# A change to a kernel

A Trainium2 kernel in Tile for eight cores. Each change is traced through the code before it is run; then its result is given, and at the end why.

## The inputs

From the reference program:

~~~python
D_MODEL = 2048
BATCH = 1
SEQ = 256
DEPTH = 1
CHUNK = 64
RET_WIDTH = D_MODEL // 2
ATT_WIDTH = D_MODEL - RET_WIDTH
RET_HEADS = 8
ATT_HEADS = 8
RET_HEAD_DIM = RET_WIDTH // RET_HEADS
ATT_HEAD_DIM = ATT_WIDTH // ATT_HEADS
MIX_WIDTH = RET_WIDTH + ATT_WIDTH
IN_WIDTH = 4 * RET_WIDTH + 3 * ATT_WIDTH
LEFT_CHUNKS = 8
BAND = (LEFT_CHUNKS + 1) * CHUNK
REL_CLIP = 128
REL_SIZE = (CHUNK - 1) + REL_CLIP + 1
D_FF = 4 * D_MODEL
ROPE_BASE = 10000.0
EPS = 1e-6
GN_EPS = 1e-5
kernel_name = "hymba_retention_chunkattn_sqrelu_block"
_drawn_inputs = setup_float32
def setup_float32(seed: int = 0) -> dict:
    key = jax.random.key(0)
    ks = jax.random.split(key, 12)
    f32 = jnp.float32
    nrm = lambda k, shape, scale: jax.random.normal(k, shape, f32) * scale
    return {
        "x": jax.random.normal(ks[0], (BATCH, SEQ, D_MODEL), f32),
        "norm1_g": 1.0 + nrm(ks[1], (DEPTH, D_MODEL), 0.05),
        "w_in": nrm(ks[2], (DEPTH, D_MODEL, IN_WIDTH), D_MODEL ** -0.5),
        "ret_norm_g": 1.0 + nrm(ks[3], (DEPTH, RET_WIDTH), 0.05),
        "q_norm_g": 1.0 + nrm(ks[4], (DEPTH, ATT_HEAD_DIM), 0.05),
        "k_norm_g": 1.0 + nrm(ks[5], (DEPTH, ATT_HEAD_DIM), 0.05),
        "rel_bias": nrm(ks[6], (DEPTH, ATT_HEADS, REL_SIZE), 0.2),
        "w_out": nrm(ks[7], (DEPTH, MIX_WIDTH, D_MODEL), MIX_WIDTH ** -0.5),
        "norm2_g": 1.0 + nrm(ks[8], (DEPTH, D_MODEL), 0.05),
        "w_ff1": nrm(ks[9], (DEPTH, D_MODEL, D_FF), D_MODEL ** -0.5),
        "w_ff2": nrm(ks[10], (DEPTH, D_FF, D_MODEL), D_FF ** -0.5),
    }
def setup_float32(seed=0):
    import zlib
    import numpy as np
    out = dict(_drawn_inputs(seed))
    spreads = {}
    factors = {'ret_norm_g': 2.876, 'q_norm_g': 8.0, 'k_norm_g': 8.0, 'rel_bias': 3.01}
    for name, (base, spread) in spreads.items():
        noise = np.random.default_rng([zlib.crc32(name.encode()), seed]).standard_normal(out[name].shape)
        drawn = base * np.exp(spread * noise) if base else spread * noise
        out[name] = __import__('jax').numpy.asarray(drawn.astype(out[name].dtype))
    for name, factor in factors.items():
        out[name] = (out[name] * factor).astype(out[name].dtype)
    return out
def setup_inputs():
    return {k: jnp.asarray(v).astype(jnp.bfloat16) for k, v in setup_float32(0).items()}
~~~

## The kernel

This version passes the check below.

~~~python
import numpy as np
import ml_dtypes
import concourse.bass as bass
from concourse import mybir
from concourse.libnrt import get_dma_mask_from_physical
from concourse.replica_groups import CoreAddress, logical_to_physical_core_id
BF = mybir.dt.bfloat16
F32 = mybir.dt.float32
ALU = mybir.AluOpType
ACTF = mybir.ActivationFunctionType
AX = mybir.AxisListType
NPBF = ml_dtypes.bfloat16
RANKS = ("core_a", "core_b", "hbm")
def input_shard_spec():
    return {
        "w_out": (None, None, RANKS),
        "w_ff1": (None, None, RANKS),
        "norm2_g": (None, RANKS),
    }
def _tables():
    half = 64
    inv = 10000.0 ** (-np.arange(half, dtype=np.float64) / half)
    ang = inv[:, None] * np.arange(256)[None, :]
    cs = np.zeros((128, 2, 256), np.float32)
    cs[:64, 0] = np.cos(ang)
    cs[64:, 0] = np.cos(ang)
    cs[:64, 1] = np.sin(ang)
    cs[64:, 1] = -np.sin(ang)
    dec = np.zeros((4, 128, 2, 384), np.float32)
    pos = np.arange(256)
    ok = (pos[None, :] // 64) >= (pos[:, None] // 64)
    for h in range(8):
        lg = np.log1p(-np.exp2(-(5.0 + h)))
        m = np.exp(lg * np.abs(pos[:, None] - pos[None, :])) * ok * 128.0 ** -0.5
        dec[h // 2, :, h % 2, :256] = m[:128, :]
        dec[h // 2, :, h % 2, 256:] = m[128:, 128:]
    eye = np.eye(128, dtype=np.float32)
    mats = np.stack([eye, eye[::-1]], axis=1)
    row = np.zeros((1, 2, 128), np.float32)
    row[0, 0, :64] = 1.0
    row[0, 1, 64:] = -1e30
    return cs, dec, mats, row
def kernel(tc, ins, outs):
    nc = tc.nc
    G = [list(range(8))]
    cs_np, dec_np, mats_np, row_np = _tables()
    cs_d = nc.inline_tensor(cs_np.astype(NPBF), "rope_tab")
    dec_d = nc.inline_tensor(dec_np.astype(NPBF), "decay_tab")
    mats_d = nc.inline_tensor(mats_np.astype(NPBF), "mats_tab")
    row_d = nc.inline_tensor(row_np.astype(NPBF), "row_tab")
    r_d = nc.dram_tensor("rel_ext", [2, 384], BF, kind="Internal")
    x, out = ins["x"][0], outs[0][0]
    w_in = ins["w_in"][0]
    win_v = w_in.rearrange("(k p) (s h c) -> p k s h c", p=128, s=7, h=4)
    w1_v = ins["w_ff1"][0].rearrange("(k p) c -> p k c", p=128)
    w2_v = ins["w_ff2"][0].rearrange("(r i p) (k c) -> p i r k c", p=128, i=8, c=256)
    w2_own = ins["w_ff2"][0].rearrange("(r i p) c -> p i r c", p=128, i=8)
    wo_v = ins["w_out"][0].rearrange("(k p) c -> p k c", p=128)
    with (
        tc.sbuf_pool(name="sb", bufs=1) as sb,
        tc.psum_pool(name="ps", bufs=1) as pp,
    ):
        def after(dma, op):
            tc.add_manual_dep(dma.ins, op.ins.name, mybir.DependencyInfo(mybir.DependencyClass.Sync, mybir.DependencyReason.DATA), reason="dma turn")
        def st(shape, dt, name):
            return sb.tile(shape, dt, name=name, tag=name)
        arm_tags = [0]
        def at(shape, dt, name):
            arm_tags[0] += 1
            return sb.tile(shape, dt, name=name, tag=f"arm{arm_tags[0]}")
        def acc(i, name):
            return pp.tile([128, 2, 256], F32, name=name, tag=f"A{i}")
        def misc(name, dt=F32, n=512):
            return pp.tile([128, n], dt, name=name, tag="B", bufs=3)
        xs = st([128, 2, 2048], BF, "xs")
        wih = [sb.tile([128, 8, 4, 256], BF, name=f"wi{i}", tag=f"big{i}") for i in range(2)]
        def wi(kt, s):
            return wih[kt // 8][:, kt % 8, s]
        wo = st([128, 16, 256], BF, "wo")
        w1 = st([128, 16, 1024], BF, "w1")
        x_v = x.rearrange("(b p) c -> p b c", p=128)
        def load_x(eng, c):
            eng.dma_start(out=xs[:, :, c * 512:(c + 1) * 512], in_=x_v[:, :, c * 512:(c + 1) * 512])
        with tc.manual_schedule(engines={mybir.EngineType.PE, mybir.EngineType.SP, mybir.EngineType.DVE, mybir.EngineType.Activation}):
            mats = st([128, 2, 128], BF, "mats")
            g1row = st([16, 128], BF, "g1row")
            load_x(nc.scalar, 0)
            nc.scalar.dma_start(out=mats[:], in_=mats_d[:])
            nc.scalar.dma_start(out=g1row[:], in_=ins["norm1_g"][0].rearrange("(k p) -> k p", p=128))
            nc.scalar.preload_act_table_set("natural_log_exp_and_others")
            idle = st([128, 512], BF, "idle")
            nc.vector.memset(idle[:], 1.0)
            pid = nc.partition_id()
            hp = nc.s_assert_within(pid >> 1, 0, 3, skip_runtime_bounds_check_because="pid is in range(8)")
            ident, flip = mats[:, 0], mats[:, 1]
            grow = st([6, 128], BF, "grow")
            rel = st([2, 192], BF, "rel")
            nc.gpsimd.dma_start(out=rel[:], in_=ins["rel_bias"][0].rearrange("(h j) r -> h j r", j=2)[bass.ds(hp, 1)].rearrange("o j r -> (o j) r"))
            nc.gpsimd.dma_start(out=grow[4:6], in_=ins["ret_norm_g"][0].rearrange("(h j p) -> h j p", p=128, j=2)[bass.ds(hp, 1)].rearrange("o j p -> (o j) p"))
            nc.gpsimd.dma_start(out=grow[0:1], in_=ins["q_norm_g"][:])
            nc.gpsimd.dma_start(out=grow[1:2], in_=ins["k_norm_g"][:])
            nc.gpsimd.dma_start(out=grow[2:4], in_=ins["norm2_g"][0].rearrange("(b p) -> b p", p=128))
            def spin(n, name):
                junk_ps = misc(name)
                for _ in range(n):
                    nc.tensor.matmul(junk_ps[:], idle[:, 0:128], idle[:], start=True, stop=True)
            ones = st([128, 128], BF, "ones")
            nc.vector.memset(ones[:], 1.0 / 128.0)
            ones_f = st([128, 128], F32, "ones_f")
            nc.vector.memset(ones_f[:], 1.0)
            eps = st([128, 2], F32, "eps")
            nc.vector.memset(eps[:, 0:1], 1e-5)
            nc.vector.memset(eps[:, 1:2], 1e-6)
            onecol = st([128, 1], BF, "onecol")
            nc.vector.memset(onecol[:], 1.0)
            g1f = st([128, 16], F32, "g1f")
            def gain1():
                g1_ps = pp.tile([128, 16], BF, name="g1_ps", tag="B", bufs=3)
                nc.tensor.transpose(g1_ps[:], g1row[:], mats[0:16, 0, 0:16])
                nc.vector.tensor_copy(g1f[:], g1_ps[:])
            gf = st([128, 7], F32, "gf")
            def gains():
                g_ps = pp.tile([128, 6], BF, name="g_ps", tag="B", bufs=3)
                nc.tensor.transpose(g_ps[:], grow[:], mats[0:6, 0, 0:6])
                nc.vector.tensor_copy(gf[:, 0:6], g_ps[:])
                nc.vector.scalar_tensor_tensor(gf[:, 6:7], gf[:, 0:1], 128.0 ** -0.5, gf[:, 1:2], ALU.mult, ALU.mult)
            rext = st([2, 384], BF, "rext")
            nc.gpsimd.tensor_copy(rext[:, 0:128], rel[:, 191:192].to_broadcast([2, 128]))
            nc.gpsimd.tensor_copy(rext[:, 128:319], rel[:, 190::-1])
            nc.gpsimd.tensor_copy(rext[:, 319:384], rel[:, 0:1].to_broadcast([2, 65]))
            nc.gpsimd.dma_start(out=r_d[:], in_=rext[:])
            r_ap = r_d[:]
            xT = st([128, 16, 256], BF, "xT")
            junk = st([128, 2, 512], BF, "junk")
            ss4 = st([128, 2, 4], F32, "ss4")
            rstd = st([128, 2], F32, "rstd")
            var_x = st([128, 2], F32, "var_x")
            rb = st([128, 256], F32, "rb")
            mix = st([128, 2, 256], BF, "mix")
            xo = st([128, 2, 256], BF, "xo")
            def flip_x(c):
                for k2 in range(2):
                    tp = pp.tile([128, 2, 256], BF, name=f"tp{c}{k2}", tag="B", bufs=3)
                    for j in range(2):
                        kt = 4 * c + 2 * k2 + j
                        for b in range(2):
                            nc.tensor.transpose(tp[:, j, b * 128:(b + 1) * 128], xs[:, b, kt * 128:(kt + 1) * 128], ident)
                    for j in range(2):
                        kt = 4 * c + 2 * k2 + j
                        if j == 0 or c == 0:
                            nc.vector.tensor_scalar(xT[:, kt], tp[:, j], g1f[:, kt:kt + 1], None, ALU.mult)
                        else:
                            nc.scalar.mul(xT[:, kt], tp[:, j], g1f[:, kt:kt + 1])
            def squares(c):
                for b in range(2):
                    nc.scalar.activation(junk[:, b], xs[:, b, c * 512:(c + 1) * 512], ACTF.Square, accum_out=ss4[:, b, c:c + 1])
            def row_scale():
                nc.vector.reduce_sum(var_x[:], ss4[:], axis=AX.X)
                nc.vector.tensor_scalar(var_x[:], var_x[:], 1.0 / 2048, 1e-6, ALU.mult, ALU.add)
                nc.scalar.activation(rstd[:], var_x[:], ACTF.Ln)
                nc.scalar.activation(rstd[:], rstd[:], ACTF.Exp, scale=-0.5)
            def row_scale_all(dg):
                for b in range(2):
                    nc.vector.tensor_scalar(dg[:, b], ident, rstd[:, b:b + 1], None, ALU.mult)
            def row_scale_rb(dg):
                rb_ps = misc("rb_ps", n=256)
                for b in range(2):
                    nc.tensor.matmul(rb_ps[:, b * 128:(b + 1) * 128], ones_f[:], dg[:, b], start=True, stop=True)
                nc.scalar.copy(rb[:], rb_ps[:])
            def load_chunk(first_seg, nseg, c):
                for kt in (2 * c, 2 * c + 1):
                    nc.sync.dma_start(out=wih[0][:, kt, 0:nseg], in_=win_v[:, kt, first_seg:first_seg + nseg, bass.ds(hp, 1), :].rearrange("p s o c -> p (s o) c"))
            def load_seg(first_seg, s):
                nc.sync.dma_start(out=wih[1][:, :, s], in_=win_v[:, 8:16, first_seg + s, bass.ds(hp, 1)].rearrange("p k o c -> p k (o c)"))
            def load_head(first_seg, nseg):
                load_chunk(first_seg, nseg, 0)
                load_x(nc.sync, 1)
                load_chunk(first_seg, nseg, 1)
                load_x(nc.sync, 2)
                load_chunk(first_seg, nseg, 2)
                load_x(nc.sync, 3)
                load_chunk(first_seg, nseg, 3)
            def proj_t(ps, s, kts):
                for kt in kts:
                    for j in range(2):
                        nc.tensor.matmul(ps[:, j], wi(kt, s)[:, j * 128:(j + 1) * 128], xT[:, kt], start=(kt == 0 and j == 0), stop=(kt == 15 and j == 1))
            def proj_h(ps, s, kts, j):
                for kt in kts:
                    nc.tensor.matmul(ps[:], wi(kt, s)[:, j * 128:(j + 1) * 128], xT[:, kt], start=(kt == 0), stop=(kt == 15))
            def proj_v(ps, s, kts):
                for kt in kts:
                    for b in range(2):
                        nc.tensor.matmul(ps[:, b], xT[:, kt, b * 128:(b + 1) * 128], wi(kt, s), start=(kt == 0 and b == 0), stop=(kt == 15 and b == 1))
            def front(segs, scale_rows):
                spin(3, "spin0")
                gain1()
                for kt in range(8):
                    if kt == 0:
                        flip_x(0)
                        squares(0)
                    if kt == 3:
                        squares(1)
                        flip_x(1)
                    if kt == 6:
                        squares(2)
                        flip_x(2)
                        squares(3)
                    if kt == 7:
                        row_scale()
                        flip_x(3)
                    for f, ps, s in segs:
                        f(ps, s, [kt])
                scale_rows()
                gains()
            def pad(n):
                for _ in range(n):
                    nc.vector.memset(tick[:], 0.0)
            tick = st([128, 1], F32, "tick")
            HI = range(8, 16)
            flat = lambda t: t[:].rearrange("p h t -> p (h t)")
            with tc.If((pid & 1) == 1) as cmp:
                load_head(4, 3)
                row = at([1, 2, 128], BF, "row")
                han = at([128, 2, 256], BF, "han")
                load_seg(4, 1)
                nc.sync.dma_start(out=row[:], in_=row_d[:])
                load_seg(4, 0)
                nc.sync.dma_start(out=han[:], in_=bass.AP(r_ap.tensor, 0, [[1, 128], [384, 2], [1, 256]]))
                load_seg(4, 2)
                psq, psk, psv = acc(0, "aq"), acc(1, "ak"), acc(2, "av")
                dg = at([128, 2, 128], BF, "adg")
                def eps_rows():
                    for b in range(2):
                        nc.vector.tensor_scalar(dg[:, b], ident, var_x[:, b:b + 1], 128e-6, ALU.mult, ALU.mult)
                front([(proj_t, psk, 1), (proj_t, psq, 0), (proj_v, psv, 2)], eps_rows)
                proj_t(psk, 1, HI)
                def sumsq(ps, nm):
                    zq = at([128, 2, 256], BF, nm + "zq")
                    for h in range(2):
                        nc.scalar.square(zq[:, h], ps[:, h])
                    return zq
                def qknorm(ps, zq, nm, gain):
                    ms = misc(nm + "ms")
                    for h in range(2):
                        nc.tensor.matmul(ms[:, h * 256:(h + 1) * 256], ones[:], zq[:, h], start=(h == 0), stop=False)
                        for b in range(2):
                            c0 = h * 256 + b * 128
                            nc.tensor.matmul(ms[:, c0:c0 + 128], ones[:], dg[:, b], start=False, stop=(h == 1 and b == 1))
                    rs = at([128, 2, 256], F32, nm + "rs")
                    o = at([128, 2, 256], BF, nm + "o")
                    for h in range(2):
                        nc.scalar.activation(rs[:, h], ms[:, h * 256:(h + 1) * 256], ACTF.Ln)
                        nc.scalar.activation(rs[:, h], rs[:, h], ACTF.Exp, scale=-0.5)
                        if gain is None:
                            nc.vector.tensor_tensor(o[:, h], ps[:, h], rs[:, h], ALU.mult)
                        else:
                            nc.vector.scalar_tensor_tensor(o[:, h], ps[:, h], gain, rs[:, h], ALU.mult, ALU.mult)
                    return o
                kz = sumsq(psk, "ak_")
                proj_t(psq, 0, range(8, 11))
                kT = qknorm(psk, kz, "ak_", None)
                proj_t(psq, 0, range(11, 16))
                qz = sumsq(psq, "aq_")
                proj_v(psv, 2, range(8, 10))
                qT = qknorm(psq, qz, "aq_", gf[:, 6:7])
                QB = ((0, 128), (128, 384))
                sps = [misc(f"as{h}", n=384) for h in range(2)]
                for h in range(2):
                    nc.tensor.matmul(sps[h][:, 0:128], flip, han[:, h, 128:256], start=True, stop=False)
                    nc.tensor.matmul(sps[h][:, 128:384], flip, han[:, h, :], start=False, stop=False)
                    for n1 in (128, 384):
                        nc.tensor.matmul(sps[h][:, n1 - 128:n1], row[:, 0], row[:, 1], start=False, stop=False)
                proj_v(psv, 2, range(10, 12))
                for h in range(2):
                    for b, (n0, n1) in enumerate(QB):
                        nc.tensor.matmul(sps[h][:, n0:n1], qT[:, h, b * 128:(b + 1) * 128], kT[:, h, 0:n1 - n0], start=False, stop=(b == 1))
                    proj_v(psv, 2, range(12 + 2 * h, 14 + 2 * h))
                spin(4, "spin5")
                nm = at([128, 2, 2], F32, "anm")
                sm = at([128, 2, 2], F32, "asm")
                p = at([128, 2, 384], BF, "ap")
                ri = at([128, 2, 2], F32, "ari")
                di = at([128, 2, 2, 128], BF, "adi")
                vA = at([128, 2, 256], BF, "vA")
                for h in range(2):
                    for b, (n0, n1) in enumerate(QB):
                        nc.vector.tensor_reduce(nm[:, h, b:b + 1], sps[h][:, n0:n1], AX.X, ALU.max, negate=True)
                    for b, (n0, n1) in enumerate(QB):
                        nc.scalar.activation(p[:, h, n0:n1], sps[h][:, n0:n1], ACTF.Exp, bias=nm[:, h, b:b + 1], accum_out=sm[:, h, b:b + 1])
                pts = []
                for h in range(2):
                    nc.vector.reciprocal(ri[:, h], sm[:, h])
                    nc.vector.tensor_tensor(di[:, h], ident.unsqueeze(1).to_broadcast([128, 2, 128]), ri[:, h].unsqueeze(2).to_broadcast([128, 2, 128]), ALU.mult)
                    pt_ps = pp.tile([128, 384], F32, name=f"apt{h}", tag=f"A{3 + h}")
                    nc.tensor.matmul(pt_ps[:, 0:128], p[:, h, 0:128], di[:, h, 0], start=True, stop=True)
                    nc.tensor.matmul(pt_ps[:, 128:256], p[:, h, 128:256], di[:, h, 1], start=True, stop=True)
                    nc.tensor.matmul(pt_ps[:, 256:384], p[:, h, 256:384], di[:, h, 1], start=True, stop=True)
                    pts.append(pt_ps)
                    nc.vector.tensor_scalar(vA[:, h], psv[:, h], rstd[:, h:h + 1], None, ALU.mult)
                for h in range(2):
                    pt = at([128, 384], BF, f"aptS{h}")
                    nc.scalar.copy(pt[:], pts[h][:])
                    y = pp.tile([128, 256], F32, name=f"ay{h}", tag=f"A{h}")
                    nc.tensor.matmul(y[:], vA[:, 0, h * 128:(h + 1) * 128], pt[:, 0:256], start=True, stop=False)
                    nc.tensor.matmul(y[:, 128:256], vA[:, 1, h * 128:(h + 1) * 128], pt[:, 256:384], start=False, stop=True)
                    nc.vector.tensor_copy(mix[:, h], y[:])
                    if h == 0:
                        pad(5)
                spin(12, "spin3")
            with cmp.Else():
                arm_tags[0] = 0
                load_head(0, 4)
                cs = at([128, 2, 256], BF, "cs")
                dec = at([128, 2, 384], BF, "dec")
                load_seg(0, 1)
                nc.sync.dma_start(out=cs[:], in_=cs_d[:])
                load_seg(0, 0)
                load_seg(0, 2)
                nc.sync.dma_start(out=dec[:], in_=dec_d[bass.ds(hp, 1)].rearrange("o p h f -> p (o h) f"))
                load_seg(0, 3)
                psq, psk, psv = acc(0, "rq"), acc(1, "rk"), acc(2, "rv")
                rdg = at([128, 2, 128], F32, "rdg")
                psg = [pp.tile([128, 256], F32, name=f"rg{h}", tag=f"A{3 + h}") for h in range(2)]
                front([(proj_t, psk, 1), (proj_t, psq, 0), (proj_v, psv, 2), *((lambda ps, s, kts, h=h: proj_h(ps, s, kts, h), psg[h], 3) for h in range(2))], lambda: row_scale_all(rdg))
                proj_t(psk, 1, range(8, 13))
                row_scale_rb(rdg)
                proj_t(psk, 1, range(13, 16))
                ct = at([128, 256], BF, "ct")
                sn = at([128, 256], BF, "sn")
                nc.gpsimd.tensor_tensor(ct[:], cs[:, 0], rb[:], ALU.mult)
                nc.gpsimd.tensor_tensor(sn[:], cs[:, 1], rb[:], ALU.mult)
                def rope(ps, nm, parts, first=None, early=None):
                    raw = at([128, 2, 256], BF, nm + "w")
                    u = at([128, 2, 256], BF, nm + "u")
                    v = at([128, 2, 256], BF, nm + "v")
                    o = at([128, 2, 256], BF, nm + "o")
                    for p in parts:
                        n = p.stop - p.start
                        def wide(tab, lo, hi):
                            return tab[lo:hi].unsqueeze(1).to_broadcast([hi - lo, n, 256])
                        nc.scalar.copy(raw[:, p], ps[:, p])
                        nc.vector.tensor_tensor(u[:, p], raw[:, p], wide(ct, 0, 128), ALU.mult)
                        nc.vector.tensor_tensor(v[0:64, p], raw[64:128, p], wide(sn, 64, 128), ALU.mult)
                        nc.vector.tensor_tensor(v[64:128, p], raw[0:64, p], wide(sn, 0, 64), ALU.mult)
                        if p.start == 1:
                            early()
                        nc.vector.tensor_tensor(o[:, p], u[:, p], v[:, p], ALU.add)
                        if p.stop == 1:
                            first(o)
                    return o
                kT = rope(psk, "rk_", (slice(0, 2),))
                proj_t(psq, 0, HI)
                sp, sm, y, ysq, var = [], [], [], [], []
                def scores(h, qT):
                    s_ps = misc(f"rs{h}", n=384)
                    nc.tensor.matmul(s_ps[:, 0:256], kT[:, h, 0:128], qT[:, h, :], start=True, stop=True)
                    nc.tensor.matmul(s_ps[:, 256:384], kT[:, h, 128:256], qT[:, h, 128:256], start=True, stop=True)
                    sp.append(s_ps)
                def mask(h):
                    sm.append(at([128, 384], BF, f"rsm{h}"))
                    nc.vector.tensor_tensor(sm[h][:], sp[h][:], dec[:, h], ALU.mult)
                def first(qT):
                    proj_v(psv, 2, range(8, 14))
                    scores(0, qT)
                    proj_v(psv, 2, range(14, 16))
                qT = rope(psq, "rq_", (slice(0, 1), slice(1, 2)), first, lambda: mask(0))
                scores(1, qT)
                vw = at([128, 2, 256], BF, "vw")
                vs = at([128, 4], F32, "vs")
                vT = at([128, 2, 256], BF, "vT")
                def blk(b, h):
                    return (slice(None), b, slice(h * 128, (h + 1) * 128))
                def center_v(h, eng=nc.vector):
                    for b in range(2):
                        nc.scalar.activation(vw[blk(b, h)], psv[blk(b, h)], ACTF.Copy, scale=rstd[:, b:b + 1], accum_out=vs[:, 2 * h + b:2 * h + b + 1])
                    eng.tensor_scalar(vs[:, 2 * h:2 * h + 2], vs[:, 2 * h:2 * h + 2], 1.0 / 128, None, ALU.mult)
                    for b in range(2):
                        eng.tensor_scalar(vT[blk(b, h)], vw[blk(b, h)], vs[:, 2 * h + b:2 * h + b + 1], None, ALU.subtract)
                rs = at([128, 2, 256], F32, "rrs")
                gz = at([128, 2, 256], F32, "gz")
                ge = at([128, 2, 256], F32, "ge")
                gy = at([128, 2, 256], F32, "gy")
                def values(h):
                    y.append(pp.tile([128, 256], F32, name=f"ry{h}", tag=f"A{h}"))
                    nc.tensor.matmul(y[h][:], vT[:, 0, h * 128:(h + 1) * 128], sm[h][:, 0:256], start=True, stop=False)
                    nc.tensor.matmul(y[h][:, 128:256], vT[:, 1, h * 128:(h + 1) * 128], sm[h][:, 256:384], start=False, stop=True)
                def square(h):
                    ysq.append(at([128, 256], BF, f"rysq{h}"))
                    nc.scalar.square(ysq[h][:], y[h][:])
                def variance(h):
                    var.append(misc(f"rvar{h}", n=256))
                    nc.tensor.matmul(var[h][:], ones[:], ysq[h][:], start=True, stop=True)
                def norm(h):
                    nc.scalar.activation(rs[:, h], var[h][:], ACTF.Ln, bias=eps[:, 0:1])
                    nc.scalar.activation(rs[:, h], rs[:, h], ACTF.Exp, scale=-0.5)
                def gate(h):
                    nc.vector.tensor_tensor(gz[:, h], psg[h][:], rb[:], ALU.mult)
                def gate_exp(h):
                    nc.scalar.activation(ge[:, h], gz[:, h], ACTF.Exp, scale=-1.0)
                def gate_sum(h):
                    nc.vector.tensor_scalar(ge[:, h], ge[:, h], 1e18, 1.0, ALU.min, ALU.add)
                    nc.vector.reciprocal(ge[:, h], ge[:, h])
                def gated(h):
                    nc.vector.scalar_tensor_tensor(gy[:, h], gz[:, h], gf[:, 4 + h:5 + h], y[h][:], ALU.mult, ALU.mult)
                def divide(h):
                    nc.vector.tensor_tensor(gy[:, h], gy[:, h], ge[:, h], ALU.mult)
                def finish(h):
                    nc.vector.tensor_tensor(mix[:, h], gy[:, h], rs[:, h], ALU.mult)
                proj_h(psg[0], 3, HI, 0)
                center_v(0)
                center_v(1, nc.gpsimd)
                values(0)
                proj_h(psg[1], 3, range(8, 12), 1)
                gate(0)
                square(0)
                mask(1)
                variance(0)
                proj_h(psg[1], 3, range(12, 16), 1)
                gate_exp(0)
                norm(0)
                gate_sum(0)
                gated(0)
                divide(0)
                gate(1)
                values(1)
                gate_exp(1)
                finish(0)
                square(1)
                spin(4, "spin6")
                variance(1)
                norm(1)
                gate_sum(1)
                gated(1)
                divide(1)
                finish(1)
                spin(8, "spin2")
            nc.gpsimd.tensor_copy(xo[:], xs[:].rearrange("p b (r c) -> p b r c", r=8)[:, :, bass.ds(pid, 1)].rearrange("p b o c -> p b (o c)"))
            for c in range(2):
                nc.sync.dma_start(out=wo[:, 8 * c:8 * c + 8], in_=wo_v[:, 8 * c:8 * c + 8])
            w1_e = w1[:].rearrange("p (r b) c -> p b r c", b=2)
            w1_ve = w1_v.rearrange("p (r b) c -> p b r c", b=2)
            w2l = sb.tile([128, 4, 2048], BF, name="w2l", tag="big0")
            w2g = sb.tile([128, 4, 8, 256], BF, name="w2g", tag="big1")
            def load_w1(n, part=None):
                b, c = divmod(n, 4)
                k = slice(2 * c, 2 * c + 2) if part is None else slice(2 * c + part, 2 * c + part + 1)
                return nc.sync.dma_start(out=w1_e[:, b, k], in_=w1_ve[:, b, k])
            def load_own(k):
                return nc.sync.dma_start(out=w2l[:, k], in_=w2_own[:, 4 + k, bass.ds(pid, 1)].rearrange("p o c -> p (o c)"))
            def load_w2(i):
                return nc.sync.dma_start(out=w2g[:, i], in_=w2_v[:, i, :, bass.ds(pid, 1)].rearrange("p r o c -> p r (o c)"))
            for n in range(3):
                load_w1(n)
            load_w1(3, 0)
            mixall = [st([128, 8, 256], BF, f"mixall{j}") for j in range(2)]
            hall = [st([128, 8, 256], BF, f"hall{j}") for j in range(2)]
            ssall = st([128, 8, 2], F32, "ssall")
            hid = [st([128, 8, 512], BF, f"hid{i}") for i in range(2)]
            recv = [st([128, 8, 256], BF, f"recv{b}") for b in range(2)]
            fin = [st([128, 8, 256], BF, f"fin{b}") for b in range(2)]
            shared = [t[:] for t in (*mixall, *hall, ssall, *hid, *recv, *fin)]
            for f in fin:
                nc.gpsimd.memset(f[:], 0.0)
            AG = "R p f -> S p R f"
            with tc.collective(replica_groups=G, shared_outs=shared, sems=11) as cc:
                sems = list(cc.sems)
                def gather(dst, src):
                    s = sems.pop(0)
                    inc = cc.remote_dma_broadcast_einops(dst[:], src, remote_sem=s, repeat=AG)
                    cc.wait_inc(s, inc, acquire=[dst[:]])
                def to_rank0(dst, src):
                    s = sems.pop(0)
                    for arm in tc.SwitchCoreId([mybir.EngineType.Pool], n=128):
                        def route(a, b):
                            pa, pb = (logical_to_physical_core_id(c, arm.node_id_4) for c in (a, b))
                            return get_dma_mask_from_physical(pa, pb), CoreAddress.from_physical(pb)
                        rank = arm.logical % 8
                        root = arm.logical - rank
                        if rank:
                            mask, to = route(arm.logical, root)
                            cc.remote_dma(dst[:, rank], src, remote_sem=s, pid=to.pnc, routing_id=to.rid, dma_engine_mask=mask)
                        else:
                            cc.wait_inc(s, sum(route(root + r, root)[0].bit_count() for r in range(1, 8)), acquire=[dst[:]])
                for j in range(2):
                    gather(mixall[j], mix[:, j])
                    if j == 0:
                        turn = cc.last_trigger
                after(load_w1(3, 1), turn)
                load_w1(4, 0)
                hT = st([128, 2, 256], BF, "hT")
                x1T = st([128, 2, 256], BF, "x1T")
                sqT = st([128, 2, 256], BF, "sqT")
                pso = [misc(f"pso{b}", n=256) for b in range(2)]
                def out_part(j, cb, rs):
                    for r in rs:
                        kt = r + j if r % 2 == 0 else 8 + r - 1 + j
                        nc.tensor.matmul(pso[cb][:], wo[:, kt, cb * 128:(cb + 1) * 128], mixall[j][:, r], start=(j == 0 and r == 0), stop=(j == 1 and r == 7))
                def residual(cb):
                    for b in range(2):
                        nc.tensor.matmul(pso[cb][:, b * 128:(b + 1) * 128], xo[:, b, cb * 128:(cb + 1) * 128], ident, start=False, stop=False)
                def ship(cb):
                    op = nc.scalar.mul(hT[:, cb], pso[cb][:], gf[:, 2 + cb:3 + cb])
                    gather(hall[cb], hT[:, cb])
                    return op
                def keep(cb):
                    nc.vector.tensor_copy(x1T[:, cb], pso[cb][:])
                    nc.scalar.square(sqT[:, cb], pso[cb][:])
                out_part(0, 0, range(8))
                residual(0)
                out_part(0, 1, range(4))
                out_part(1, 0, range(8))
                ship(0)
                out_part(0, 1, range(4, 8))
                residual(1)
                out_part(1, 1, range(8))
                op = ship(1)
                keep(0)
                keep(1)
                spin(3, "spin4")
                after(load_w1(4, 1), op)
                for n in range(5, 8):
                    load_w1(n)
                for k in range(4):
                    load_own(k)
                load_w2(0)
                pf = [acc(i, f"ff{i}") for i in range(4)]
                aT = st([128, 4, 2, 256], BF, "aT")
                def own_x1():
                    ssp = misc("ssp", n=2)
                    for b in range(2):
                        for cb in range(2):
                            nc.tensor.matmul(ssp[:, b:b + 1], sqT[:, cb, b * 128:(b + 1) * 128], onecol[:], start=(cb == 0), stop=(cb == 1))
                    ssl = st([128, 2], F32, "ssl")
                    nc.vector.tensor_copy(ssl[:], ssp[:])
                    gather(ssall, ssl[:])
                    xt_ps = pp.tile([128, 2, 256], BF, name="xt_ps", tag="B", bufs=3)
                    for b in range(2):
                        for cb in range(2):
                            nc.tensor.transpose(xt_ps[:, b, cb * 128:(cb + 1) * 128], x1T[:, cb, b * 128:(b + 1) * 128], ident)
                    x1 = st([128, 2, 256], BF, "x1")
                    nc.vector.tensor_copy(x1[:], xt_ps[:])
                    return x1
                x1 = None
                for r in range(8):
                    if r == 4:
                        x1 = own_x1()
                    for i in range(8):
                        nc.tensor.matmul(pf[i // 2][:, i % 2], w1[:, 2 * r, i * 128:(i + 1) * 128], hall[0][:, r], start=(r == 0 and i % 2 == 0), stop=False)
                for n in range(4):
                    for r in range(8):
                        for i in range(2):
                            c0 = (2 * n + i) * 128
                            nc.tensor.matmul(pf[n][:, i], w1[:, 2 * r + 1, c0:c0 + 128], hall[1][:, r], start=False, stop=(r == 7 and i == 1))
                    rl = sb.tile([128, 2, 256], F32, name=f"rl{n}", tag="rl", bufs=2)
                    for i in range(2):
                        nc.scalar.activation(rl[:, i], pf[n][:, i], ACTF.Relu)
                        op = nc.vector.tensor_tensor(aT[:, n, i], rl[:, i], rl[:, i], ALU.mult)
                    if n < 2:
                        gather(hid[n], aT[:, n].rearrange("p i t -> p (i t)"))
                    if n == 1:
                        after(load_w2(1), op)
                        load_w2(2)
                        load_w2(3)
                r2 = st([128, 2], F32, "r2")
                nc.vector.reduce_sum(r2[:], ssall[:].rearrange("p r b -> p b r"), axis=AX.X)
                nc.vector.tensor_scalar(r2[:], r2[:], 1.0 / 2048, 1e-6, ALU.mult, ALU.add)
                nc.vector.reciprocal(r2[:], r2[:])
                stage = [st([128, 8, 256], BF, f"stage{b}") for b in range(2)]
                banks = (("A0", "A1", "A2", "A4"), ("A3", "B", "B", "B"))
                for b in range(2):
                    pr = [pp.tile([128, 512], F32, name=f"pr{b}{c}", tag=t, bufs=3 if t == "B" else 1) for c, t in enumerate(banks[b])]
                    for k in range(4):
                        for c in range(4):
                            nc.tensor.matmul(pr[c][:], aT[:, 2 + k // 2, k % 2, b * 128:(b + 1) * 128], w2l[:, k, c * 512:(c + 1) * 512], start=(k == 0), stop=(k == 3))
                    for c in range(4):
                        dst = stage[b][:, 2 * c:2 * c + 2].rearrange("p r c -> p (r c)")
                        if c % 2 == 0:
                            nc.scalar.copy(dst, pr[c][:])
                        else:
                            nc.vector.tensor_copy(dst, pr[c][:])
                    s = sems.pop(0)
                    inc = cc.remote_dma_broadcast_einops(recv[b][:], stage[b][:], remote_sem=s, rearrange="R P S F -> S P R F")
                    cc.wait_inc(s, inc, acquire=[recv[b][:]])
                base = st([128, 2, 256], F32, "base")
                s4 = st([128, 4, 256], F32, "s4")
                py = [pp.tile([128, 256], F32, name=f"py{b}", tag=f"A{b}") for b in range(2)]
                yo = st([128, 2, 256], BF, "yo")
                out_v = out.rearrange("(b p) (r c) -> b p r c", p=128, r=8)
                for b in range(2):
                    nc.vector.tensor_tensor(s4[:], recv[b][:, 0:4], recv[b][:, 4:8], ALU.add)
                    nc.vector.tensor_tensor(s4[:, 0:2], s4[:, 0:2], s4[:, 2:4], ALU.add)
                    nc.vector.tensor_tensor(s4[:, 0], s4[:, 0], s4[:, 1], ALU.add)
                    nc.vector.scalar_tensor_tensor(base[:, b], s4[:, 0], r2[:, b:b + 1], x1[:, b], ALU.mult, ALU.add)
                    for i in range(4):
                        for r in range(8):
                            nc.tensor.matmul(py[b][:], hid[i // 2][:, r, (i % 2) * 256 + b * 128:(i % 2) * 256 + (b + 1) * 128], w2g[:, i, r], start=(i == 0 and r == 0), stop=(i == 3 and r == 7))
                    nc.vector.scalar_tensor_tensor(yo[:, b], py[b][:], r2[:, b:b + 1], base[:, b], ALU.mult, ALU.add)
                    to_rank0(fin[b], yo[:, b])
                    nc.sync.dma_start(out=out_v[b][:, 0], in_=yo[:, b])
                    nc.sync.dma_start(out=out_v[b][:, 1:8], in_=fin[b][:, 1:8])
~~~

## The check

Each version is built for the chip and then run in the instruction-level simulator with its race detector on. The run must end, and the outputs must be finite and agree with the reference within bounds. A version can fail by a data race, a semaphore race, a deadlock, NaN or inf, wrong values, a read of memory that it has not written, or a refusal by the build. The simulator fills memory that was never written with NaN and refuses most reads of bytes that still belong to an earlier tile. Tile gives a tile its slot at its first write; tiles of one tag take their slots in the order in which the code first writes them, while other ready work may be reordered; a deadlock over slots is found when the kernel is built.

## Change 1, to the kernel above

~~~diff
--- before.py
+++ after.py
@@ -108,9 +108,8 @@
             nc.vector.memset(ones[:], 1.0 / 128.0)
             ones_f = st([128, 128], F32, "ones_f")
             nc.vector.memset(ones_f[:], 1.0)
-            eps = st([128, 2], F32, "eps")
-            nc.vector.memset(eps[:, 0:1], 1e-5)
-            nc.vector.memset(eps[:, 1:2], 1e-6)
+            eps = st([128, 1], F32, "eps")
+            nc.vector.memset(eps[:], 1e-5)
             onecol = st([128, 1], BF, "onecol")
             nc.vector.memset(onecol[:], 1.0)
             g1f = st([128, 16], F32, "g1f")
@@ -240,16 +239,15 @@
                         nc.scalar.square(zq[:, h], ps[:, h])
                     return zq
                 def qknorm(ps, zq, nm, gain):
-                    ms = misc(nm + "ms")
+                    ms = [pp.tile([128, 256], F32, name=f"{nm}ms{h}", tag=f"A{3 + h}") for h in range(2)]
                     for h in range(2):
-                        nc.tensor.matmul(ms[:, h * 256:(h + 1) * 256], ones[:], zq[:, h], start=(h == 0), stop=False)
-                        for b in range(2):
-                            c0 = h * 256 + b * 128
-                            nc.tensor.matmul(ms[:, c0:c0 + 128], ones[:], dg[:, b], start=False, stop=(h == 1 and b == 1))
+                        nc.tensor.matmul(ms[h][:], ones[:], zq[:, h], start=True, stop=False)
+                        nc.tensor.matmul(ms[h][:], ones[:], flat(dg), start=False, stop=True)
                     rs = at([128, 2, 256], F32, nm + "rs")
                     o = at([128, 2, 256], BF, nm + "o")
                     for h in range(2):
-                        nc.scalar.activation(rs[:, h], ms[:, h * 256:(h + 1) * 256], ACTF.Ln)
+                        nc.scalar.activation(rs[:, h], ms[h][:], ACTF.Ln)
+                    for h in range(2):
                         nc.scalar.activation(rs[:, h], rs[:, h], ACTF.Exp, scale=-0.5)
                         if gain is None:
                             nc.vector.tensor_tensor(o[:, h], ps[:, h], rs[:, h], ALU.mult)
@@ -287,25 +285,39 @@
                         nc.vector.tensor_reduce(nm[:, h, b:b + 1], sps[h][:, n0:n1], AX.X, ALU.max, negate=True)
                     for b, (n0, n1) in enumerate(QB):
                         nc.scalar.activation(p[:, h, n0:n1], sps[h][:, n0:n1], ACTF.Exp, bias=nm[:, h, b:b + 1], accum_out=sm[:, h, b:b + 1])
-                pts = []
+                rc = misc("rc")
+                rcs = at([128, 2, 256], F32, "rcs")
+                pts, y = [], []
+                def inverse(h):
+                    nc.vector.reciprocal(ri[:, h], sm[:, h])
+                    nc.gpsimd.tensor_tensor(di[:, h], ident.unsqueeze(1).to_broadcast([128, 2, 128]), ri[:, h].unsqueeze(2).to_broadcast([128, 2, 128]), ALU.mult)
+                def turned(h, copy):
+                    pt_ps = pp.tile([128, 384], F32, name=f"apt{h}", tag=f"A{3 + h}")
+                    for c in range(3):
+                        nc.tensor.matmul(pt_ps[:, c * 128:(c + 1) * 128], p[:, h, c * 128:(c + 1) * 128], ident, start=True, stop=True)
+                    pts.append(at([128, 384], BF, f"aptS{h}"))
+                    copy(pts[h][:], pt_ps[:])
+                def spread(h):
+                    nc.tensor.matmul(rc[:, h * 256:(h + 1) * 256], idle[:, 0:128], di[:, h].rearrange("p b q -> p (b q)"), start=True, stop=True)
+                def values(h):
+                    y.append(pp.tile([128, 256], F32, name=f"ay{h}", tag=f"A{h}"))
+                    nc.tensor.matmul(y[h][:], vA[:, 0, h * 128:(h + 1) * 128], pts[h][:, 0:256], start=True, stop=False)
+                    nc.tensor.matmul(y[h][:, 128:256], vA[:, 1, h * 128:(h + 1) * 128], pts[h][:, 256:384], start=False, stop=True)
+                nc.vector.tensor_scalar(vA[:, 0], psv[:, 0], rstd[:, 0:1], None, ALU.mult)
+                inverse(0)
+                nc.vector.tensor_scalar(vA[:, 1], psv[:, 1], rstd[:, 1:2], None, ALU.mult)
+                turned(0, nc.vector.tensor_copy)
+                inverse(1)
+                turned(1, nc.scalar.copy)
+                values(0)
+                spread(0)
+                values(1)
+                spread(1)
+                nc.scalar.copy(rcs[:], rc[:].rearrange("p (h q) -> p h q", h=2))
                 for h in range(2):
-                    nc.vector.reciprocal(ri[:, h], sm[:, h])
-                    nc.vector.tensor_tensor(di[:, h], ident.unsqueeze(1).to_broadcast([128, 2, 128]), ri[:, h].unsqueeze(2).to_broadcast([128, 2, 128]), ALU.mult)
-                    pt_ps = pp.tile([128, 384], F32, name=f"apt{h}", tag=f"A{3 + h}")
-                    nc.tensor.matmul(pt_ps[:, 0:128], p[:, h, 0:128], di[:, h, 0], start=True, stop=True)
-                    nc.tensor.matmul(pt_ps[:, 128:256], p[:, h, 128:256], di[:, h, 1], start=True, stop=True)
-                    nc.tensor.matmul(pt_ps[:, 256:384], p[:, h, 256:384], di[:, h, 1], start=True, stop=True)
-                    pts.append(pt_ps)
-                    nc.vector.tensor_scalar(vA[:, h], psv[:, h], rstd[:, h:h + 1], None, ALU.mult)
-                for h in range(2):
-                    pt = at([128, 384], BF, f"aptS{h}")
-                    nc.scalar.copy(pt[:], pts[h][:])
-                    y = pp.tile([128, 256], F32, name=f"ay{h}", tag=f"A{h}")
-                    nc.tensor.matmul(y[:], vA[:, 0, h * 128:(h + 1) * 128], pt[:, 0:256], start=True, stop=False)
-                    nc.tensor.matmul(y[:, 128:256], vA[:, 1, h * 128:(h + 1) * 128], pt[:, 256:384], start=False, stop=True)
-                    nc.vector.tensor_copy(mix[:, h], y[:])
+                    nc.vector.tensor_tensor(mix[:, h], y[h][:], rcs[:, h], ALU.mult)
                     if h == 0:
-                        pad(5)
+                        pad(6)
                 spin(12, "spin3")
             with cmp.Else():
                 arm_tags[0] = 0
@@ -364,7 +376,6 @@
                     scores(0, qT)
                     proj_v(psv, 2, range(14, 16))
                 qT = rope(psq, "rq_", (slice(0, 1), slice(1, 2)), first, lambda: mask(0))
-                scores(1, qT)
                 vw = at([128, 2, 256], BF, "vw")
                 vs = at([128, 4], F32, "vs")
                 vT = at([128, 2, 256], BF, "vT")
@@ -391,7 +402,7 @@
                     var.append(misc(f"rvar{h}", n=256))
                     nc.tensor.matmul(var[h][:], ones[:], ysq[h][:], start=True, stop=True)
                 def norm(h):
-                    nc.scalar.activation(rs[:, h], var[h][:], ACTF.Ln, bias=eps[:, 0:1])
+                    nc.scalar.activation(rs[:, h], var[h][:], ACTF.Ln, bias=eps[:])
                     nc.scalar.activation(rs[:, h], rs[:, h], ACTF.Exp, scale=-0.5)
                 def gate(h):
                     nc.vector.tensor_tensor(gz[:, h], psg[h][:], rb[:], ALU.mult)
@@ -399,38 +410,41 @@
                     nc.scalar.activation(ge[:, h], gz[:, h], ACTF.Exp, scale=-1.0)
                 def gate_sum(h):
                     nc.vector.tensor_scalar(ge[:, h], ge[:, h], 1e18, 1.0, ALU.min, ALU.add)
-                    nc.vector.reciprocal(ge[:, h], ge[:, h])
                 def gated(h):
                     nc.vector.scalar_tensor_tensor(gy[:, h], gz[:, h], gf[:, 4 + h:5 + h], y[h][:], ALU.mult, ALU.mult)
                 def divide(h):
+                    nc.gpsimd.tensor_scalar(ge[:, h], ge[:, h], -1.0, None, ALU.pow)
                     nc.vector.tensor_tensor(gy[:, h], gy[:, h], ge[:, h], ALU.mult)
                 def finish(h):
                     nc.vector.tensor_tensor(mix[:, h], gy[:, h], rs[:, h], ALU.mult)
-                proj_h(psg[0], 3, HI, 0)
                 center_v(0)
+                proj_h(psg[0], 3, range(8, 12), 0)
+                scores(1, qT)
+                proj_h(psg[0], 3, range(12, 16), 0)
+                proj_h(psg[1], 3, range(8, 10), 1)
+                values(0)
+                proj_h(psg[1], 3, range(10, 14), 1)
                 center_v(1, nc.gpsimd)
-                values(0)
-                proj_h(psg[1], 3, range(8, 12), 1)
                 gate(0)
                 square(0)
+                gate_exp(0)
+                gated(0)
+                gate_sum(0)
+                divide(0)
+                variance(0)
+                proj_h(psg[1], 3, range(14, 16), 1)
+                norm(0)
+                finish(0)
                 mask(1)
-                variance(0)
-                proj_h(psg[1], 3, range(12, 16), 1)
-                gate_exp(0)
-                norm(0)
-                gate_sum(0)
-                gated(0)
-                divide(0)
+                spin(2, "spin6")
+                values(1)
                 gate(1)
-                values(1)
                 gate_exp(1)
-                finish(0)
                 square(1)
-                spin(4, "spin6")
                 variance(1)
                 norm(1)
+                gated(1)
                 gate_sum(1)
-                gated(1)
                 divide(1)
                 finish(1)
                 spin(8, "spin2")
~~~

### Trace

1. The hunks in order.
 - `eps` shrinks to `[128, 1]` holding 1e-5.
 - `qknorm` swaps one "B" bank for two tiles on tags A3/A4, uses `flat(dg)`, and puts both Ln before the Exp pair.
 - The attention tail transposes raw `p` with `ident`, spreads reciprocals through `rc` (tag "B") into `rcs` (new arm tile), and multiplies `y` at the end. `di` moves to GpSimd and `pad` becomes 6.
 - `scores(1, qT)` leaves its place after `rope`.
 - `norm` uses `eps[:]`.
 - `gate_sum` loses its reciprocal; `divide` gains a GpSimd `pow`.
 - The retention tail is reordered, and `spin6` runs 2 matmuls.

2. `eps`. Does anything still read column 1? The only reader printed is `norm`, with `bias=eps[:]`, a [128,1] operand filled by `memset(eps[:], 1e-5)`. The row-norm epsilon is an immediate 1e-6 in `row_scale`. Closed.

3. `qknorm` values. `dg` is [128,2,128]; `flat(dg)` merges it to 256 columns, column b*128+t holding `ident*var_x*128e-6`. `ones` is 1/128, so the second matmul adds var*1e-6 to each token's column, as the two per-block matmuls did. Each `ms[h]` has its own bank: start=True on 256 columns, then start=False on the same 256. The Trainium skill's PSUM page says the first matmul's flag clears its bank's bits and later ones without it add. A3 and A4 are separate banks, so h=1's start cannot clear h=0's bits. `flat` is defined before the `If`. Closed.

4. `qknorm` slots. A3/A4 have one slot each. First writes in this arm are ak_ms0/1, aq_ms0/1, apt0/1. aq_ms0 waits for the Ln read of ak_ms0. On ScalarE the k Lns and Exps precede `qz = sumsq(...)`, and PE reaches the q matmuls only after `qz` anyway. apt0 waits for the q Ln, which precedes the scores that feed `p`. No wait points backwards.

5. Attention "B" slots. After `g_ps` the order is as0, as1, spin5, rc, spin3 over three slots. Could `rc` wait on something behind it? Its first write is `spread(0)`, after `values(0)`. as0 is last read by the h=0 Exp, which needs only matmuls and `tensor_reduce` issued earlier. spin5's junk has no reader. spin3 needs one more free slot; as1's last Exp is likewise earlier. Closed.

6. Attention engine order.
 - PE: turned(0), turned(1), values(0), spread(0), values(1), spread(1), spin3.
 - DVE: four maxima, vA0, reciprocal 0, vA1, copy of apt0, reciprocal 1, mix 0, pads, mix 1.
 - ScalarE: four Exps, copy of apt1, copy of `rc`.
 - Pool: di0, di1.

 turned(0) needs only `p` h=0 and bank A3. Copy 0 waits for it, and PE goes on to turned(1), which waits for no DVE work after copy 0. values(0) needs both vA writes and pts[0]. spread(1) needs di1, which needs reciprocal 1, issued after copy 0. The `rc` copy waits for both spreads and the mixes wait for that copy. The graph has no cycle.

7. Attention values. `p.T @ ident` gives key-by-query blocks: columns 0–127 are queries 0–127 by keys 0–127, 128–255 are queries 128–255 by keys 0–127, 256–383 are queries 128–255 by keys 128–255. `values` uses 0:256 against vA block 0 and 256:384 against block 1 into columns 128:256, as before. `idle` is all 1.0, so `rc[:, h*256+b*128+q]` is the reciprocal for that query on every partition. Multiplying `y[h]` after the sum equals scaling `p` first. Exponentials are at most 1 and each row's sum is at least about 1, so bf16 is ample. `rc`'s second start=True clears its bank's bits, but nothing accumulates there afterwards and the data stays. All 512 columns are written before the copy reads them.

8. Operand legality. `di` on GpSimd reads `ident` and `ri` and writes `di`, all SBUF. Mixed bf16/fp32 inputs occur also in the `ct` product there. The mix multiply has one PSUM input (`y`) and one SBUF input (`rcs`), so the single-PSUM-input rule for VectorE holds. Both operands of `spread` are bf16. `y` sits on A0/A1, whose q and k projections were last read in `qknorm`.

9. SBUF space. In the If arm rcs becomes arm16 (2048 bytes), aptS0 arm17, aptS1 arm18. In the Else arm those are vs, vT (1024) and rrs (2048). arm16 grows from 768 to 2048; arm17 and arm18 keep their maxima.
 - xs, two big, wo, w1: 81920.
 - Other early tiles, padded to 32 bytes: 17568.
 - Shared tiles: 49216.
 - hT to yo, with rl and stage: 27712.
 - 24 arm tags: 31488.

 The total is 207904 against about 208 KiB, leaving about 4,900. It fits.

10. Retention list indices. `sm` gets entry 0 from `mask(0)` in `rope`; `sp` entry 1 comes from the moved `scores(1)`, before `mask(1)`. `vw`, `vs` and `vT` are allocated before `center_v(0)`. Arm numbering stays rysq0 22, rsm1 23, rysq1 24. Names hold.

11. Retention PE order: psg0 8–11, scores(1), psg0 12–15, psg1 8–9, values(0), psg1 10–13, variance(0), psg1 14–15, spin6, values(1), variance(1), spin2. Could another group break psg0's or psg1's accumulation? psg0 is A3, psg1 A4, y0 A0 and scores "B"; each is its own bank, so no flag touches another's bits. `gate(0)` reads psg0 after kt 15, and `gate(1)` comes after psg1's kt 15.

12. Retention "B" slots: rb_ps, rs0, rs1, rvar0, spin6, rvar1, spin2. rvar0 reuses a slot free after the `rb` copy or `mask(0)`. Even if rs1 holds its slot until `mask(1)`, DVE reaches `mask(1)` after `finish(0)`, which needs `norm(0)`, hence variance(0), ahead on PE. spin6 does not need rs1's slot: rs0 was released by `mask(0)`, and rvar0 had another. rvar1 comes after values(1), which already waits for `mask(1)`. No cycle.

13. Retention cross-engine chain. DVE does gate(0), gated(0), gate_sum(0), then the multiply after Pool's pow, then finish(0) and mask(1). Pool's pow needs gate_sum(0), and its center_v(1) needs only ScalarE copies issued before square(0). Neither Pool chain requires mask(1). gate_exp(0) precedes norm(0) on ScalarE and waits for gate(0) only. values(1) then has vT and sm[1]; square(1) follows gate_exp(1), which needs gate(1), after mask(1). All runs forward.

14. `pow`. `gate_sum` leaves min(e, 1e18)+1, between 1 and about 1e18; power -1.0 equals the old reciprocal and stays finite. Overflowed exponentials are still clamped first. `ge` is fp32 in SBUF. The Trainium skill does not say whether GpSimd takes ALU `pow`; nothing printed forbids it. This stays a residual build risk. Ordering of the in-place write between DVE and Pool is derived from tile accesses.

15. Weighing. No cycle, unwritten read or wrong index was found. The riskiest new access is `rc`, two start=True groups in one bank followed by a full read; it is closed by `spread(0)` and `spread(1)` covering 512 columns without later accumulation. Less certain are `pow` on GpSimd and the SBUF margin. A pass is the forecast.

Verdict before the run: it passes the check (chance of passing: 87 in 100).

### Result

The version was refused by the build.

~~~text
AssertionError: tensor_scalar on nc.gpsimd: op0=pow and op1=bypass must each be one of bypass, add, subtract, mult, max, min, is_equal, is_gt, is_ge, is_le, is_lt, the Pool engine's TENSOR_SCALAR op set (neuron-cc: NCC_IXCG966 "Instruction engine check failed (Pool)"; a bit-vector op pair is a Vector-engine-only form there, NCC_IBIR766). not_equal and the bit-vector ops run on nc.vector.tensor_scalar; divide, pow, mod and abs_max on neither engine's tensor_scalar
~~~

## Trying a fix

The message refuses a `tensor_scalar` on `nc.gpsimd` with `op0=pow` and `op1=bypass`: `pow` is outside the Pool engine's listed set. The line is `nc.gpsimd.tensor_scalar(ge[:, h], ge[:, h], -1.0, None, ALU.pow)`, which change 1 put into `divide` when it took `nc.vector.reciprocal` out of `gate_sum`. The first call, `divide(0)`, already stops the build. Step 14 had the right line but left it as a risk. A repair has to supply 1/`ge` before the multiply by a legal instruction. The message bars `pow` and `divide` from both engines' `tensor_scalar`, so changing only the engine would fail too. `nc.vector.reciprocal`, used by the passing kernel on the same slices, belongs in `divide`, which keeps the new order. The other Pool `tensor_scalar` calls, in `center_v`, use the allowed `mult` and `subtract`.

~~~diff
--- before.py
+++ after.py
@@ -414,5 +414,5 @@
                     nc.vector.scalar_tensor_tensor(gy[:, h], gz[:, h], gf[:, 4 + h:5 + h], y[h][:], ALU.mult, ALU.mult)
                 def divide(h):
-                    nc.gpsimd.tensor_scalar(ge[:, h], ge[:, h], -1.0, None, ALU.pow)
+                    nc.vector.reciprocal(ge[:, h], ge[:, h])
                     nc.vector.tensor_tensor(gy[:, h], gy[:, h], ge[:, h], ALU.mult)
                 def finish(h):
~~~

The refused operation is gone; the reciprocal on VectorE reads the clamped sum from `gate_sum` and precedes the multiply on the same engine. It adds no tile, slot or wait on Pool, so the retention order stays acyclic. The refusal may have hidden a later fault: the GpSimd product for `di` with two broadcast inputs, the moved `scores(1, qT)`, or the margin of about 4,900 bytes. The first is a `mult` on SBUF operands, and the others trace clean, so a pass is likely. Chance of passing: 89 in 100.

The patched version passed the check.

The run confirms that the rest of change 1 builds and passes as a whole with `nc.vector.reciprocal` in `divide`; it was not run on a chip. The patch cures the fault for the check. It gives up one part of the change: the inverse of `ge` no longer runs on GpSimd. The new order of the retention tail stays. No other printed line needs the same repair.

## Why change 1 failed

The deciding rule comes from the message alone: each engine's `tensor_scalar` accepts only its own set of ALU ops, and the build refuses one outside that set, so values, slots and order play no part. Before the change these lines were safe because `gate_sum` took the inverse with `nc.vector.reciprocal`, a call of its own that is given no ALU op to choose, and GpSimd was given only products and differences there.

On a chip. The build refuses this version, so no program exists and nothing reaches a chip.

The trace in hindsight. Step 14 reached the deciding line and did not settle it. It wrote "nothing printed forbids it" and left `pow` as "a residual build risk", so legality was taken from the absence of a rule. Step 8 had checked operands in the attention arm only. The printed code gave a warning, though no proof: every other GpSimd `tensor_scalar` uses `mult` or `subtract`, and every other reciprocal uses `nc.vector.reciprocal`. The exact op set is printed only in the message.

Step 15 ranked the risks wrongly: it named `rc` as the riskiest new access and forecast a pass with the `pow` form unsettled. The patched version keeps `rc` as the change wrote it, and it passed.

Step 9's total of 207904 bytes holds on a recount. The patched version adds no tile, so the total is the same there, and space was not the obstacle.

To carry over. When a change moves arithmetic to GpSimd, check the ALU op against the op set of that exact instruction form on that engine; `tensor_scalar` with `pow` is refused there, while VectorE's `reciprocal` computes the same inverse by an instruction that the build accepts.
